# A change to a kernel

A Trainium2 kernel in raw Bass for eight cores. Each change is traced through the code before it is run; then its result is given, and at the end why.

## The inputs

From the reference program:

~~~python
D_MODEL = 1024
BATCH = 1
SEQ = 1024
DEPTH = 1
CHUNK = 64
Q_BLOCK = 128
EPS = 1e-6
A_HEADS = 8
A_HEAD_DIM = 64
A_Q_LORA = 256
A_KV_LORA = 256
IDX_HEADS = 8
IDX_DIM = 64
IDX_TOPK_MAX = 256
ATTN_SCALE = A_HEAD_DIM ** -0.5
IDX_SCALE = (IDX_HEADS * IDX_DIM) ** -0.5
B_HEADS = 4
B_HEAD_DIM = 128
B_QK = B_HEADS * B_HEAD_DIM
CONV_WIDTH = 4
REL_BUCKETS = 32
REL_MAX_DIST = 128
MEM_LEN = 256
X_HEADS = 4
X_HEAD_DIM = 128
P_HEADS = 8
N_KEYS = 128
N_EXPERTS = N_KEYS * N_KEYS
P_TOPK = 16
P_QDIM = 256
P_TOKEN_BLOCK = 128
COL_WIDTHS = (A_Q_LORA, A_KV_LORA, IDX_DIM, IDX_HEADS, B_QK, B_QK, B_QK, B_QK, B_HEADS, B_HEADS)
IN_COLS = sum(COL_WIDTHS)
MIX_WIDTH = A_HEADS * A_HEAD_DIM + B_HEADS * B_HEAD_DIM
kernel_name = 'hybrid_dsa_gdn_peer_block'
~~~

The reference program's inputs, by name, type and shape, before any split over the cores:

~~~text
x: float32 [1, 1024, 1024]
mem: float32 [1, 256, 1024]
g_mix: float32 [1, 1024]
w_in: float32 [1, 1024, 2640]
g_cq: float32 [1, 256]
g_ckv: float32 [1, 256]
g_kidx: float32 [1, 64]
w_uq: float32 [1, 256, 8, 64]
w_iq: float32 [1, 256, 8, 64]
w_uk: float32 [1, 256, 8, 64]
w_uv: float32 [1, 256, 8, 64]
rel_bias: float32 [32, 8]
conv_w: float32 [1, 4, 1536]
A_log: float32 [1, 4]
dt_bias: float32 [1, 4]
g_onorm: float32 [1, 128]
w_out: float32 [1, 1024, 1024]
g_cross: float32 [1, 1024]
g_mem: float32 [1, 1024]
wq_x: float32 [1, 1024, 4, 128]
wk_x: float32 [1, 1024, 4, 128]
wv_x: float32 [1, 1024, 4, 128]
wo_x: float32 [1, 4, 128, 1024]
g_ffn: float32 [1, 1024]
w_pq: float32 [1, 1024, 8, 256]
sub_keys: float32 [1, 8, 2, 128, 128]
u_emb: float32 [1, 16384, 1024]
v_emb: float32 [1, 16384, 1024]
g_final: float32 [1024]
~~~

## The kernel

This version passes the check below. Parts that the changes do not touch are left out, as marked.

~~~python
from contextlib import ExitStack, contextmanager
import math
import numpy as np
import concourse.bass as bass
from concourse import mybir
P = 128
CORES = 8
D_MODEL, SEQ = 1024, 1024
NT = SEQ // P
OWN = NT - 1
DK = D_MODEL // P
CHUNK = 64
EPS = 1e-6
A_HEADS, A_DIM, A_LORA = 8, 64, 256
IDX_HEADS, IDX_DIM, TOPK = 8, 64, 256
B_HEADS, B_DIM = 4, 128
B_QK = B_HEADS * B_DIM
CONV = 4
MEM, X_HEADS, X_DIM = 256, 4, 128
P_HEADS, N_KEYS, P_TOPK = 8, 128, 16
# ... lines 21 to 23 left out
NREL = 3 * P
COL_IDX = 2 * A_LORA
COL_QKV = COL_IDX + IDX_DIM + IDX_HEADS
COL_Z = COL_QKV + 3 * B_QK
# ... lines 28 to 49 left out
class Part:
    def __init__(self, nc, block):
        self.nc, self.block, self.sems = nc, block, []
    def signals(self, name, names):
        sems = {n: self.nc.alloc_semaphore(f"{name}_{n}") for n in names.split()}
        self.sems += list(sems.values())
        return sems
# ... lines 57 to 66 left out
    def then(self, ins):
        self.n += 1
        ins.then_inc(self.sem, 1)
        self.eng.wait_ge(self.sem, self.base + self.n)
# ... lines 71 to 77 left out
def after(eng, ends):
    for sem, value in ends:
        eng.wait_ge(sem, value)
def keep_busy(pe, bank, ident, n):
    for _ in range(n):
        pe.matmul(bank.rearrange("p (a n) -> p a n", n=P), lhsT=ident, rhs=bcast(ident, 1, 4), start=True, stop=True)
def product(pe, out, lhsT, rhs, chunks):
    for k in range(chunks):
        (lh, ll), (rh, rl) = lhsT(k), rhs(k)
        pe.matmul(out, lhsT=lh, rhs=rh, start=(k == 0), stop=False)
# ... lines 88 to 94 stand in the diff
    x_tiles = [OWN, *range(OWN)]
    tiles = [("x", t) for t in x_tiles] + [("mem", t) for t in range(MT)]
    N = len(tiles)
    place = {tile: n for n, tile in enumerate(tiles)}
    cols = lambda i: slice(i * W, (i + 1) * W)
    pieces = [("q", 0, w_in[:, :, 0:W]), ("z", 0, w_in[:, :, COL_Z:COL_Z + W]), ("k", 0, by_k("wk_x")[:, :, cols(0)]), ("k", 1, by_k("wk_x")[:, :, cols(1)]),
              ("v", 0, by_k("wv_x")[:, :, cols(0)]), ("z", 1, w_in[:, :, COL_Z + W:COL_Z + 2 * W]), ("v", 1, by_k("wv_x")[:, :, cols(1)])]
    jobs = [("lat", 0), ("lat", 1), ("lat", 2), ("lat", 3), ("piece", 0), ("lat", 4), ("lat", 5), ("piece", 1), ("lat", 6), ("lat", 7), *(("piece", j) for j in range(2, len(pieces)))]
    NJ, SLOTS = len(jobs), 4
    job_of = {job: i for i, job in enumerate(jobs)}
    HALF_K = DK // 2
    with ExitStack() as ctx:
        sb = lambda n, sh, dt=F32: ctx.enter_context(nc.sbuf_tensor(n, sh, dt))
        turned = [sb(f"in_turned{i}", [P, DK, P])[:, :, :] for i in range(NX - 1)] + [scales.rearrange("p (k n) -> p k n", k=DK)]
# ... lines 109 to 115 stand in the diff
        lat_weight, piece_weight = sb("in_lat_weight", [P, DK * N_LAT]), sb("in_weight", [P, DK * W])
        weight = [z[:, 0:DK * W].rearrange("p (k n) -> p k n", k=DK) for z in (piece_weight, lat_weight)]
        lat_weight = lat_weight[:, :].rearrange("p (k n) -> p k n", k=DK)
        low_, high_ = sb("in_low", [P, NW, DK, W], F32R), sb("in_high", [P, NW, DK, W], F32R)
# ... lines 120 to 126 stand in the diff
        half_k = lambda i: slice(i * HALF_K, (i + 1) * HALF_K)
        split_of = lambda n: tuple(half[:, :, toks(tiles[n][1])] for half in ((hT, hL) if tiles[n][0] == "x" else (memH, memL)))
        sum_of = lambda n: (psm[:, 0:1], psb[:, 0:1], psb[:, 512:513])[n % 3]
        is_k = [kind == "piece" and pieces[which][0] == "k" for kind, which in jobs]
        def wait_evac(eng, i):
            if is_k[i]:
                eng.wait_ge(s["k_evac"], sum(is_k[:i + 1]))
            else:
                eng.wait_ge(s["evac"], i + 1 - sum(is_k[:i + 1]))
        @block.sync
        def _(sp):
            def load_turned(n):
                kind, t = tiles[n]
                if n >= NX:
                    sp.wait_ge(s["lowed"], n - NX + 1)
                sp.dma_start(turned[n % NX], a[f"{kind}_turned"][t]).then_inc(s[f"turned_loaded{n % NX}"], 16)
            sp.dma_start(gain[:, :, :], a["g_in"]).then_inc(s["gain_loaded"], 16)
# ... lines 144 to 148 left out
            sp.dma_start(*loads[0]).then_inc(s["ident_loaded"], 16)
            for dst, src in loads[1:]:
                sp.dma_start(dst, src).then_inc(s["rest_loaded"], 16)
            sp.wait_ge(s["rest_loaded"], 16 * (len(loads) - 1))
        @block.gpsimd
        def _(pool):
            def load_piece(j):
                if j >= NW:
                    pool.wait_ge(s["piece_low"], j - NW + 1)
                elif j == 1:
                    pool.wait_ge(s["lat_low"], 2)
                pool.dma_start(weight[j % NW], pieces[j][2]).then_inc(s[f"piece_loaded{j % NW}"], 16)
            def invert(n):
                pool.wait_ge(s["meaned"], n + 1)
                pool.tensor_tensor(rinv[:, n:n + 1], rinv[:, n:n + 1], power[:, :], ALU.pow).then_inc(s["inverted"], 1)
            pool.memset(ones[:, :], 1.0)
            pool.memset(power[:, :], -0.5).then_inc(s["power_ready"], 1)
            pool.wait_ge(s["power_ready"], 1)
            pool.wait_ge(s["lat_high"], 2)
# ... lines 168 to 183 left out
        def _(pe):
            def spread(n, out):
                return pe.matmul(out, lhsT=rinv[:, n:n + 1].to_broadcast([P, P]), rhs=ident, start=True, stop=True)
            def sum_up(n):
                if n == 0:
                    pe.wait_ge(s["power_ready"], 1)
                else:
                    wait(pe, s["meaned"], n - 2)
                pe.wait_ge(s["reduced"], n + 1)
                pe.matmul(sum_of(n), lhsT=sums[:, n % NS], rhs=ones[:, :], start=True, stop=True).then_inc(s["summed"], 1)
            def latents(n, out):
                at = toks(tiles[n][1])
                pe.wait_ge(s["high"], n + 1)
                for k in range(DK):
                    if n == 0 and k % HALF_K == 0:
                        pe.wait_ge(s["lat_high"], k // HALF_K + 1)
                    pe.matmul(out, lhsT=hT[:, k, at], rhs=lat_high[:, k, :], start=(k == 0), stop=False)
                pe.wait_ge(s["lowed"], n + 1)
# ... lines 202 to 204 left out
                for k in range(DK):
                    if n == 0 and k % HALF_K == 0:
                        pe.wait_ge(s["lat_low"], k // HALF_K + 1)
                    last = pe.matmul(out, lhsT=hT[:, k, at], rhs=lat_low[:, k, :], start=False, stop=(k == DK - 1))
                return last
            def piece(j, out):
                kind, high, low = pieces[j][0], high_[:, j % NW], low_[:, j % NW]
# ... lines 212 to 220 left out
                pe.wait_ge(s["piece_high"], j + 1)
                if kind in "kv":
                    pe.wait_ge(s["lowed"], N)
# ... lines 224 to 226 left out
                for m in range(2 if kind in "kv" else 1):
# ... lines 228 to 230 left out
                    if m == 0 and kind == "k":
                        pe.wait_ge(s["piece_low"], j + 1)
                    for k in range(DK):
                        pe.matmul(part, lhsT=lhs_low(m)(k), rhs=rhs_high(m)(k), start=False, stop=False)
                    if m == 0 and kind != "k":
                        pe.wait_ge(s["piece_low"], j + 1)
# ... lines 237 to 239 left out
            for i, (kind, which) in enumerate(jobs):
# ... lines 241 to 243 left out
                if kind == "lat":
                    last = latents(which, slot[:, 0:N_LAT])
                else:
                    last = piece(which, slot)
                last.then_inc(s["mm"], 1)
                if i == job_of["piece", 2]:
                    pe.wait_ge(s["ident_loaded"], 16)
                    pe.wait_ge(s["inverted"], N)
                    for m in range(MT):
                        last = spread(place["mem", m], psm[:, toks(m)])
                    last.then_inc(s["mem_spread"], 1)
# ... lines 255 to 262 stand in the diff
            def squares(n):
                act.wait_ge(s[f"turned_loaded{n % NX}"], 16 * (n // NX + 1))
                if n >= 2:
                    act.wait_ge(s["reduced"], n - 1)
                act.activation(squares_[:, n % 2], turned[n % NX], ACT.Square).then_inc(s["squared"], 1)
            def lat_split(i):
                act.wait_ge(s[f"lat_loaded{i}"], 16)
                act.activation(lat_high[:, half_k(i), :], lat_weight[:, half_k(i), :], ACT.Copy).then_inc(s["lat_high"], 1)
            def piece_high(j):
                act.wait_ge(s[f"piece_loaded{j % NW}"], 16 * (j // NW + 1))
                if j >= NW:
                    act.wait_ge(s["mm"], job_of["piece", j - NW] + 1)
                act.activation(high_[:, j % NW], weight[j % NW], ACT.Copy).then_inc(s["piece_high"], 1)
            def high(n):
                act.wait_ge(s["gained"], n + 1)
                act.activation(split_of(n)[0], turned[n % NX], ACT.Copy).then_inc(s["high"], 1)
            def token_squares(src, scale, to):
                nonlocal squared
                if squared:
                    act.wait_ge(s["tok_squared"], squared)
                act.activation(tok_junk[:, 0:src.shape[1]], src, ACT.Square, scale=scale, accum_out=ssq[:, to:to + 1]).then_inc(s["tok_squared"], 1)
                squared += 1
            def latents_out(n):
                i, t = job_of["lat", n], tiles[n][1]
                act.wait_ge(s["mm"], i + 1)
                act.wait_ge(s["inverted"], n + 1)
                src, scale = psl[:, i % SLOTS, :], rinv[:, n:n + 1]
                token_squares(src[:, 0:A_LORA], scale, t)
                token_squares(src[:, L_IDX:L_W], scale, NT + 1 + t)
                act.activation(lat[:, t, :], src[:, 0:N_LAT], ACT.Copy, scale=scale).then_inc(s["evac"], 1)
            def piece_out(j):
                i, (kind, m, _) = job_of["piece", j], pieces[j]
                act.wait_ge(s["mm"], i + 1)
                src, own = psl[:, i % SLOTS, :], rinv[:, place["x", OWN]:place["x", OWN] + 1]
                if kind == "q":
                    token_squares(src[:, 0:A_LORA], own, NT)
                    act.activation(cq[:, :], src[:, 0:A_LORA], ACT.Copy, scale=own).then_inc(s["evac"], 1)
                elif kind == "z":
                    act.activation(zs[:, m * W:(m + 1) * W], src[:, 0:W], ACT.Silu, scale=own).then_inc(s["evac"], 1)
                else:
                    act.wait_ge(s["inverted"], N)
# ... lines 304 to 306 left out
                    last.then_inc(s["evac"], 1)
# ... lines 308 to 332 left out
            high(7)
            squares(8)
            piece_high(2)
            latents_out(5)
            high(8)
            squares(9)
            high(9)
            piece_high(3)
# ... lines 341 to 343 left out
            act.wait_ge(s["mem_spread"], 1)
            act.activation(mem_scales[:, :], psm[:, 0:MEM], ACT.Copy).then_inc(s["mem_scales"], 1)
            act.wait_ge(s["x_spread"], 1)
            act.activation(scales, psb[:, :], ACT.Copy)
            piece_high(4)
            piece_high(5)
            piece_high(6)
# ... lines 351 to 357 stand in the diff
            def gained(n):
                dve.wait_ge(s["squared"], n + 1)
                of = gain[:, 0 if tiles[n][0] == "x" else 1, :]
                dve.tensor_tensor(turned[n % NX], turned[n % NX], bcast(of, 2, P), ALU.mult).then_inc(s["gained"], 1)
            def reduced(n):
                if n >= NS:
                    dve.wait_ge(s["summed"], n - NS + 1)
                dve.tensor_reduce(sums[:, n % NS], squares_[:, n % 2].rearrange("p k n -> p n k"), AX.X, ALU.add).then_inc(s["reduced"], 1)
            def mean(n):
                dve.wait_ge(s["summed"], n + 1)
                dve.tensor_scalar(rinv[:, n:n + 1], sum_of(n), 1.0 / D_MODEL, EPS, ALU.mult, ALU.add).then_inc(s["meaned"], 1)
            def low(n):
                dve.wait_ge(s["high"], n + 1)
                high, low = split_of(n)
                dve.tensor_tensor(low, turned[n % NX], high.bitcast(F32), ALU.subtract).then_inc(s["lowed"], 1)
            def lat_split(i):
                dve.wait_ge(s["lat_high"], i + 1)
                dve.tensor_tensor(lat_low[:, half_k(i), :], lat_weight[:, half_k(i), :], lat_high[:, half_k(i), :].bitcast(F32), ALU.subtract).then_inc(s["lat_low"], 1)
            def piece_low(j):
                dve.wait_ge(s["piece_high"], j + 1)
                dve.tensor_tensor(low_[:, j % NW], weight[j % NW], high_[:, j % NW].bitcast(F32), ALU.subtract).then_inc(s["piece_low"], 1)
            def keys_out(j):
                i, m = job_of["piece", j], pieces[j][1]
                dve.wait_ge(s["mm"], i + 1)
                dve.wait_ge(s["mem_scales"], 1)
                dve.tensor_tensor(xkT[:, 2 * m:2 * m + 2, :], psl[:, i % SLOTS, :].rearrange("p (i n) -> p i n", i=2), bcast(mem_scales[:, :], 1, 2), ALU.mult).then_inc(s["k_evac"], 1)
            dve.memset(epst[:, :], EPS).then_inc(s["eps_ready"], 1)
            dve.wait_ge(s["gain_loaded"], 16)
# ... lines 386 to 414 left out
            piece_low(1)
            gained(7)
            reduced(7)
            low(7)
            mean(5)
            gained(8)
            reduced(8)
            low(8)
            mean(6)
            piece_low(2)
            gained(9)
            reduced(9)
            low(9)
            mean(7)
            piece_low(3)
            mean(8)
            mean(9)
            keys_out(2)
            piece_low(4)
# ... lines 434 to 440 stand in the diff
SMALLEST_NORMAL = 1.1754943508222875e-38
class Columns:
    def __init__(self, found):
        self.f = lambda c: found[:, c:c + 1]
        self.i = lambda c: found[:, c:c + 1].bitcast(I32)
def count_above(act, s, score, junk, col, n):
    wait(act, s["guessed"], n)
    act.activation(junk, score, ACT.Sign, bias=col.f(GUESS), accum_out=col.f(COUNT)).then_inc(s["counted"], 1)
def keep_bit(dve, order, s, col, bit, n, first=0):
# ... lines 450 to 460 left out
    if bit:
        dve.tensor_scalar(i(GUESS), i(FOUND), 1 << (bit - 1), None, ALU.bitwise_or).then_inc(s["guessed"], 1)
        dve.wait_ge(s["guessed"], n + first)
def select_top(dve, order, score, adm, col, counted, wide, done):
# ... lines 465 to 479 left out
    order.then(dve.tensor_scalar(counted[0], score, f(UPPER), 0.0, ALU.is_ge, ALU.add, accum_out=f(COUNT)))
# ... lines 481 to 484 left out
    order.then(dve.tensor_scalar(counted[1], score, f(LOWER), 0.0, ALU.is_gt, ALU.add, accum_out=f(COUNT)))
# ... lines 486 to 495 left out
    dve.scalar_tensor_tensor(score, wide[0], MASKED, adm, ALU.mult, ALU.min).then_inc(done, 1)
# ... lines 497 to 503 left out
def project_delta(nc, part, a, hT, hL, scales, wc, nat, qn, ident, score, found, before):
# ... lines 505 to 510 left out
    normed = [kind != "v" for kind, _ in chunks]
    normed_to = lambda c: sum(normed[:c + 1])
    plain_to = lambda c: c + 1 - normed_to(c)
    NORMED = sum(normed)
# ... lines 515 to 519 left out
    with ExitStack() as ctx:
        sb = lambda n, sh, dt=F32: ctx.enter_context(nc.sbuf_tensor(n, sh, dt))
# ... lines 522 to 524 left out
        ssq, rinv = (sb(f"pj_{n}", [P, NORMED, NT]) for n in ("ssq", "rinv"))
        cw, power, junk = sb("pj_cw", [P, CH, CONV]), sb("pj_power", [P, NT]), sb("pj_junk", [P, SEQ])
        psn = ctx.enter_context(nc.psum_tensor("pj_psn", [P, 2, 1024], F32))
        pst = ctx.enter_context(nc.psum_tensor("pj_pst", [P, 2, 1024], F32))
# ... lines 529 to 549 left out
        def _(sp):
            after(sp, before)
# ... lines 552 to 556 left out
        def _(pe):
            after(pe, before)
            def to_token_major(c):
                if c >= 2:
                    wait_staged(pe, c - 2)
                for i, part in enumerate(parts_of(c)):
                    pe.wait_ge(s["silu_done"], parts_to(c) + i + 1)
# ... lines 564 to 570 stand in the diff
                    pe.wait_ge(s["conv_done"], parts_to(c - 1))
                for i, part in enumerate(parts_of(c)):
                    cols = slice(SEQ - QT, SEQ) if is_q[c] else part
                    out = psn[:, c % 2, part.start:part.start + cols.stop - cols.start]
                    for k in range(DK):
                        pe.matmul(out, lhsT=wch[:, c % 2, k, :], rhs=hT[:, k, cols], start=(k == 0), stop=False)
                        pe.matmul(out, lhsT=wch[:, c % 2, k, :], rhs=hL[:, k, cols], start=False, stop=False)
                    if i == 0:
                        wait_low(pe, c)
                    for k in range(DK):
                        last = pe.matmul(out, lhsT=wcl[:, c % 2, k, :], rhs=hT[:, k, cols], start=False, stop=(k == DK - 1))
# ... lines 582 to 587 left out
            keep_busy(pe, psn[:, 0, 0:512], ident, 2)
        @block.scalar
        def _(act):
# ... lines 591 to 596 left out
            def token_major_out(c):
                src = pst[:, c % 2, :].rearrange("p (t n) -> p t n", t=NT)
                if normed[c]:
                    wait(act, s["squared"], normed_to(c) - 1)
# ... lines 601 to 608 left out
                if normed[c]:
                    last.then_inc(s["squared"], 1)
            def last_tap(c, i):
# ... lines 612 to 616 left out
                act.activation(conv[:, c % 2, part], psn[:, c % 2, src], ACT.Copy, scale=cw[:, place[c], CONV - 1:CONV]).then_inc(s["tap_done"], 1)
# ... lines 618 to 645 left out
        def _(pool):
# ... lines 647 to 649 left out
            def invert(c):
                if normed[c]:
                    r, n = normed_to(c) - 1, tiles_of(c)
                    pool.wait_ge(s["squared"], r + 1)
                    order.then(pool.tensor_scalar(rinv[:, r, 0:n], ssq[:, r, 0:n], 1.0, EPS, ALU.mult, ALU.add))
                    pool.tensor_tensor(rinv[:, r, 0:n], rinv[:, r, 0:n], power[:, 0:n], ALU.pow).then_inc(s["inverted"], 1)
# ... lines 656 to 662 left out
        def _(dve):
# ... lines 664 to 667 left out
            def stage_out(c):
# ... lines 669 to 672 left out
                dve.wait_ge(s["inverted"], r + 1)
                if is_q[c]:
                    dve.tensor_scalar(qn[:, chunks[c][1], :], src[:, 0], rinv[:, r, 0:1], B_DIM ** -0.5, ALU.mult, ALU.mult).then_inc(s["key_staged"], 1)
                else:
                    dve.tensor_tensor(nat[:, :, chunks[c][1], :], src, bcast(rinv[:, r, :], 2, P), ALU.mult).then_inc(s["key_staged"], 1)
            def scale(c, i):
# ... lines 679 to 681 left out
                dve.tensor_tensor(out, out, scales[:, tokens], ALU.mult).then_inc(s["scaled"], 1)
# ... lines 683 to 686 left out
            for c in range(CH):
                for i, part in enumerate(parts_of(c)):
# ... lines 689 to 695 left out
                    for tap in reversed(range(CONV - 1)):
# ... lines 697 to 699 left out
                        else:
                            first = max(part.start, back)
# ... lines 702 to 717 left out
def shape_constants():
# ... lines 719 to 722 left out
    tri = np.stack([same & j_le_i, same, even, ~even], 1)
    row, col = i[:, None] % CHUNK, np.arange(CHUNK)[None, :]
    first_level = (row // SQUARE == col // SQUARE) & (row // SUB % 2 == 1) & (col // SUB % 2 == 0)
    rel = np.arange(NREL) - (NEAR - 1)
# ... lines 727 to 731 left out
    relhot = (b == bucket[None, :]).astype(np.float32) - (b == half - 1).astype(np.float32)
    f = lambda z: np.ascontiguousarray(z).astype(np.float32)
    return {
        "ident": f(np.eye(P)), "flip": f(np.eye(P)[::-1]), "tri": f(tri),
# ... lines 736 to 738 left out
        "submask": f(row // SUB == col // SUB),
        "subeye": f(np.broadcast_to(np.eye(SUB).reshape(1, -1), (P, SUB * SUB))),
        "relhot": f(relhot), "iota": f(np.broadcast_to(i[None, :], (P, P))),
    }
def admissible(core):
    m = np.zeros((P, SEQ), np.float32)
# ... lines 745 to 767 stand in the diff
        banks += [(lambda t, j=j: cq[:, j * P:(j + 1) * P], (0,), j, cqT[:, j, :]) for j in range(2)]
        banks += [(lambda t, j=j: lat[:, t, j * P:(j + 1) * P], range(half * 4, half * 4 + 4), 2 + j, latT[:, j, half * 512:(half + 1) * 512]) for half in range(2) for j in range(2)]
        wcol = lambda n, m: (lambda k: w[n][:, k, m * P:(m + 1) * P])
        jobs = [("w_iq", wcol("w_iq", m), lambda k: cqT[:, k, :], P, qiT[:, m, :], 1.0, 4) for m in range(4)]
        hcol = lambda n, h: (lambda k: w[n][:, k, h * A_DIM:(h + 1) * A_DIM])
        jobs += [("w_uq", wcol("w_uq", m), lambda k: cqT[:, k, :], P, None, A_DIM ** -0.5, 4) for m in range(A_HEADS // 2)]
        index_from = len(jobs)
        jobs += [("w_uk", hcol("w_uk", h), None, 512, keysT[:, h, :], 1.0, 8) for h in range(A_HEADS)]
        nj = len(jobs)
        early_bank = lambda i: 1 + i % (USED - 1)
        PAIRS = IDX_HEADS // 2
        pair_bank = lambda pair: 4 * (pair % 2)
        late_bank = lambda i: (i - index_from) % 3
# ... lines 781 to 791 stand in the diff
            sp.dma_start(a["bias_rows"], rowb[:, :]).then_inc(s["bias_stored"], 16)
            for dst, src in early:
                sp.dma_start(dst, src).then_inc(s["early_loaded"], 16)
            sp.wait_ge(s["evac"], index_from)
            by_pair = qT[:, :, :].rearrange("p (m two) n -> p m two n", two=2)
            for half in range(2):
                here, there = (slice(r * A_DIM, (r + 1) * A_DIM) for r in (half, 1 - half))
                sp.dma_start(by_pair[there, :, half], by_pair[here, :, half]).then_inc(s["queries_copied"], 16)
            sp.wait_ge(s["bias_stored"], 16)
            sp.wait_ge(s["early_loaded"], 16 * len(early))
            sp.wait_ge(s["queries_copied"], 32)
# ... lines 803 to 811 stand in the diff
            def gates():
                act.activation(beta[:, :, :], lat[:, :, L_B:L_B + B], ACT.Sigmoid).then_inc(s["beta_ready"], 1)
                act.wait_ge(s["rows_loaded"], 32)
                act.activation(alog[:, :], alog[:, :], ACT.Exp).then_inc(s["alog_done"], 1)
                act.wait_ge(s["dt_added"], 1)
                act.activation(size[:, :, :], gate[:, :, :], ACT.Abs).then_inc(s["abs_done"], 1)
                act.wait_ge(s["abs_done"], 1)
                act.activation(soft[:, :, :], size[:, :, :], ACT.Exp, scale=-1.0).then_inc(s["negexp_done"], 1)
# ... lines 820 to 830 left out
            for h in range(H):
                act.wait_ge(s["index_mm"], h // 2 + 1)
                if h >= 3:
                    act.wait_ge(s["relu_used"], h - 2)
                at = pair_bank(h // 2) + 2 * (h % 2)
                act.activation(dots_[:, h % 3, :], ps[:, at:at + 2, :].rearrange("p a n -> p (a n)"), ACT.Relu).then_inc(s["relu_done"], 1)
                if h % 2:
                    next(steps, None)
            for i in range(index_from, nj):
                name, lhsT, rhs, width, out, scale, needs = jobs[i]
                act.wait_ge(s["proj_mm"], i + 1)
                act.activation(out, ps[:, late_bank(i), 0:width], ACT.Copy, scale=scale).then_inc(s["evac"], 1)
                n = i - index_from - 1
                if 0 <= n < BITS_FIRST:
                    if n == 0:
                        act.wait_ge(s["relu_used"], H)
# ... lines 847 to 856 stand in the diff
                for b, t in enumerate(tiles):
                    last = pe.transpose(ps[:, i % USED, b * P:(b + 1) * P], src(t), consts["ident"])
                last.then_inc(s["transposed"], 1)
            def job(i):
                name, lhsT, rhs, width, out, scale, needs = jobs[i]
                pe.wait_ge(s[name], 16)
                bank = early_bank(i) if i < index_from else late_bank(i)
                if i < index_from:
                    pe.wait_ge(s["lat_ready"], max(needs, bank + 1))
                if i >= index_from + 3:
                    pe.wait_ge(s["evac"], i - 2)
                elif USED - 1 <= i < index_from:
                    pe.wait_ge(s["evac"], i - USED + 2)
                if name != "w_uk":
                    for k in range(2):
                        last = pe.matmul(ps[:, bank, 0:width], lhsT=lhsT(k), rhs=rhs(k), start=(k == 0), stop=(k == 1))
                else:
                    for k in range(2):
                        for half in range(2):
                            moving = latT[:, k, half * 512:(half + 1) * 512]
                            last = pe.matmul(ps[half * A_DIM:(half + 1) * A_DIM, bank, 0:width], lhsT=lhsT(k), rhs=moving, start=(k == 0), stop=(k == 1))
                last.then_inc(s["proj_mm"], 1)
            for i in range(index_from):
                job(i)
            pe.wait_ge(s["evac"], index_from)
            pe.wait_ge(s["lat_ready"], len(banks))
            pe.wait_ge(s["bias_ready"], 1)
            for pair in range(PAIRS):
                if pair >= 2:
                    pe.wait_ge(s["relu_done"], 2 * (pair - 1))
                for c in range(2):
                    for h in (2 * pair, 2 * pair + 1):
                        last = pe.matmul(ps[:, pair_bank(pair) + 2 * (h % 2) + c, :], lhsT=qiT[rows_of(h), pair, :], rhs=idxT[rows_of(h), c * 512:(c + 1) * 512], start=True, stop=True)
                last.then_inc(s["index_mm"], 1)
            pe.wait_ge(s["relu_done"], 2 * (PAIRS - 1))
            pe.wait_ge(s["tri_loaded"], 16)
            pe.wait_ge(s["gate_ready"], 1)
            for i in range(4):
                last = pe.matmul(ps[:, 3, i * 32:(i + 1) * 32], lhsT=tri[:, i, :], rhs=gate[:, :, :].rearrange("p t h -> p (t h)"), start=True, stop=True)
            last.then_inc(s["sums_mm"], 1)
# ... lines 897 to 913 stand in the diff
            last.then_inc(s["normed"], 1)
# ... lines 915 to 920 stand in the diff
            dve.tensor_tensor(gate[:, :, :], lat[:, :, L_A:L_A + B], row(dtb), ALU.add).then_inc(s["dt_added"], 1)
            def evac(i):
                name, lhsT, rhs, width, out, scale, needs = jobs[i]
                dve.wait_ge(s["proj_mm"], i + 1)
                if name == "w_uq":
                    for half in range(2):
                        r = slice(half * A_DIM, (half + 1) * A_DIM)
                        last = dve.tensor_scalar(qT[r, 2 * (i - 4) + half, :], ps[r, early_bank(i), 0:width], scale, None, ALU.mult)
                    last.then_inc(s["evac"], 1)
                else:
                    dve.tensor_scalar(out, ps[:, early_bank(i), 0:width], scale, None, ALU.mult).then_inc(s["evac"], 1)
# ... lines 932 to 957 left out
            dve.wait_ge(s["adm_loaded"], 16)
            for h in range(H):
                dve.wait_ge(s["relu_done"], h + 1)
                dve.scalar_tensor_tensor(score, dots_[:, h % 3, :], widx[:, h:h + 1], score if h else adm, ALU.mult, ALU.add).then_inc(s["relu_used"], 1)
                dve.wait_ge(s["relu_used"], h + 1)
# ... lines 963 to 966 left out
def mixers(nc, part, a, heads, gatings, nat, qn, zs, score, found, adm, mix, spare, consts, late):
    H, B, W4 = A_HEADS, B_HEADS, B_HEADS * P
    LAG = 0
    keysT, qT, latT, w_uv, v = heads
    beta, g, eg, etail, dch, beg = gatings
    ident, dmask, lev = (consts[n] for n in ("ident", "dmask", "lev"))
    with ExitStack() as ctx:
        sb = lambda n, sh, dt=F32: ctx.enter_context(nc.sbuf_tensor(n, sh, dt))
# ... lines 975 to 1002 left out
        ps = ctx.enter_context(nc.psum_tensor("mx_ps", [P, 8, 512], F32))
# ... lines 1004 to 1027 left out
        def _(sp):
            sp.dma_start(shifted.rearrange("p (h c) -> p h c", h=H), bass.AP(a["bias_rows"].tensor, 0, [[1, P], [NREL, H], [1, NEAR]])).then_inc(s["shifted_loaded"], 16)
# ... lines 1030 to 1041 left out
            sp.wait_ge(s["dots_mm"], H)
# ... lines 1043 to 1045 left out
        def _(pe):
# ... lines 1047 to 1052 left out
            def k_transposed(t):
# ... lines 1054 to 1057 left out
                in_chunks(lambda h, c: row_bank[t % 2][chunk(c), h], lambda h, c: g[chunk(c), t, h:h + 1].to_broadcast([CHUNK, CHUNK]), lambda h, c: ident[chunk(c), chunk(c)]).then_inc(s["row_mm"], 1)
# ... lines 1059 to 1080 left out
            flip(3).then_inc(s["bias_mm"], 1)
            pe.wait_ge(s["intra_ready"], 1)
            in_chunks(lambda h, c: narrow(4 + c)[places(h, c), h // 2], lambda h, c: intra[chunk(c), h, :], lambda h, c: ident[chunk(c), chunk(c)]).then_inc(s["intraT_mm"], 1)
# ... lines 1084 to 1200 left out
                if weighed:
                    if (i - LAG) % 2 == 0:
                        weigh_values((i - LAG) // 2 - 1)
                if merged:
                    chunk_uw(i)
            pe.wait_ge(s["outT_ready"], H // 2)
# ... lines 1207 to 1213 stand in the diff
                act.wait_ge(s["k_mm"], t + 1)
                if t >= 2:
                    act.wait_ge(s["kk_mm"], t - 1)
                act.activation(kT_[:, t % 2], bank[4], ACT.Copy).then_inc(s["kT_ready"], 1)
                act.wait_ge(s["dexp_ready"], t + 1)
                act.activation(decay[:, t % 2], decay[:, t % 2], ACT.Exp).then_inc(s["decay_ready"], 1)
# ... lines 1220 to 1222 left out
            act.wait_ge(s["bias_mm"], 1)
# ... lines 1224 to 1244 left out
            for i in range(STEPS):
# ... lines 1246 to 1253 left out
                if weighed:
                    act.wait_ge(s["max_ready"], n + 1)
                    act.activation(logit[n % 2][:, :], logit[n % 2][:, :], ACT.Exp, bias=nmax[:, n:n + 1], accum_out=rsum[:, n:n + 1]).then_inc(s["exp_done"], 1)
# ... lines 1257 to 1280 left out
        def _(pool):
# ... lines 1282 to 1316 left out
            pool.wait_ge(s["bias_mm"], 1)
# ... lines 1318 to 1345 left out
        def _(dve):
# ... lines 1347 to 1415 left out
            def logits(h):
# ... lines 1417 to 1419 left out
                dve.tensor_tensor(logit[h % 2][:, :], psS, score, ALU.add).then_inc(s["logit_done"], 1)
# ... lines 1421 to 1444 left out
            dve.wait_ge(s["exp_done"], H)
# ... lines 1446 to 1449 left out
            dve.tensor_tensor(mix[:, 0:W4].rearrange("p (h d) -> p h d", h=H), ps[:, 2, :].rearrange("p (h d) -> p h d", h=H), bcast(ainv[:, :], 2, A_DIM), ALU.mult).then_inc(s["mixed"], 1)
# ... lines 1451 to 1455 left out
def cross_attention(nc, part, mix, x, w, ident, first, first_loaded, late, late_loaded, wq, wo, kT, v, gain_cross, gain_ffn, places, outT, squares_out, half_before, before):
    H, SCALE = X_HEADS, X_DIM ** -0.5
    HALF_K = DK // 2
    with ExitStack() as ctx:
        sb = lambda n, sh: ctx.enter_context(nc.sbuf_tensor(f"ca_{n}", sh, F32))
# ... lines 1461 to 1466 left out
        largest, nmax, rsum, rinv = (sb(n, [P, H]) for n in ("largest", "nmax", "rsum", "rinv"))
        ssq, scale, power = sb("ssq", [P, 2]), sb("scale", [P, 1]), sb("power", [P, 1])
        ps = ctx.enter_context(nc.psum_tensor("ca_ps", [P, 8, 512], F32))
# ... lines 1470 to 1560 left out
        def _(dve):
# ... lines 1562 to 1581 left out
            dve.tensor_scalar(nmax[:, :], largest[:, :], scale[:, 0:1], None, ALU.mult).then_inc(s["max_ready"], 1)
            for h in range(H):
                dve.wait_ge(s["exp_done"], h + 1)
                order.then(dve.reciprocal(rinv[:, h:h + 1], rsum[:, h:h + 1]))
                dve.tensor_scalar(prob[:, h, :], prob[:, h, :], rinv[:, h:h + 1], None, ALU.mult).then_inc(s["prob_ready"], 1)
# ... lines 1587 to 1594 left out
def experts(nc, part, a, x, hT, squares, gain_row, w_pq, keys, consts, final_gain, out, stored, late_loaded, late_count, half_before, before):
    H, K, W = P_HEADS, P_TOPK, 8
    NC = K + (W - 1) * W + (K - W)
    LAST, HALF_K = NC - (K - W), DK // 2
    SLOTS, NB, PARTS_AT = H * K, 9, (0, 5)
    NORM_STEPS = 1 + 2 * 3
    FIRST = (0, 1, 3)
    ident, iota = consts["ident"], consts["iota"]
    with ExitStack() as ctx:
        sb = lambda n, sh, dt=F32: ctx.enter_context(nc.sbuf_tensor(n, sh, dt))
        hrow = sb("ex_hrow", [P, D_MODEL])
        qT, sc = sb("ex_qT", [P, 2, 2, P]), sb("ex_sc", [P, 2, 2, N_KEYS])
# ... lines 1607 to 1616 left out
        ssq, rinv, power = sb("ex_ssq", [P, 2]), sb("ex_rinv", [P, 2]), sb("ex_power", [P, 1])
# ... lines 1618 to 1635 left out
        def _(pool):
# ... lines 1637 to 1648 left out
            pool.wait_ge(s["squared"], 2)
# ... lines 1650 to 1681 left out
        def _(act):
            after(act, before)
            def route(h):
# ... lines 1685 to 1687 left out
                act.activation(qT[:, h % 2].rearrange("p i n -> p (i n)"), psq[:, h % 2, 0:2 * P], ACT.Copy).then_inc(s["q_ready"], 1)
# ... lines 1689 to 1694 left out
                act.activation(gate[:, h, :], best[:, :], ACT.Exp, bias=nbest[:, :], scale=rinv_x, accum_out=gsum[:, h:h + 1]).then_inc(s["exp_done"], 1)
            def slot(n):
# ... lines 1697 to 1702 left out
                act.activation(weight[:, at], act_[:, at], ACT.Copy, scale=gate[:, n // K, n % K:n % K + 1]).then_inc(s["weighed"], 1)
# ... lines 1704 to 1708 left out
                act.activation(diag[:, n % 2, :], ident, ACT.Copy, scale=weight[:, at]).then_inc(s["diag_ready"], 1)
            by_heads(route, slot)
            for half in range(2):
                act.wait_ge(s["y_added"], half + 1)
                act.activation(half_of(junk[:, 0, :], half), half_of(x, half), ACT.Square, accum_out=ssq[:, half:half + 1]).then_inc(s["squared"], 1)
            act.wait_ge(s["gained"], 2)
            act.wait_ge(s["norm_step"], NORM_STEPS)
            act.activation(half_of(y, 1), half_of(y, 1), ACT.Copy, scale=rinv_y).then_inc(s["y_ready"], 1)
# ... lines 1717 to 1719 left out
        def _(dve):
# ... lines 1721 to 1790 left out
            for half in range(2):
                dve.wait_ge(s["y_added"], half + 1)
                dve.tensor_tensor(half_of(y, half), half_of(x, half), half_of(final_gain, half), ALU.mult).then_inc(s["gained"], 1)
            dve.wait_ge(s["gained"], 1)
# ... lines 1795 to 1802 left out
CONSTANTS = ("ident", "flip", "relhot", "iota", "dmask", "lev", "submask", "subeye", "block_rows")
GAINS = {"g_cross": DK, "g_ffn": DK, "g_lat": 5}
def hybrid_block(nc, a, out):
    whole = lambda t: t[tuple(slice(None) for _ in t.shape)]
    by_k = lambda n: a[n].rearrange("(k p) c -> p k c", p=P)
    stored, wo_loaded, late_loaded = (nc.alloc_semaphore(n) for n in ("output_stored", "wo_loaded", "late_loaded"))
    with ExitStack() as ctx:
        def sb(stack, name, shape, dt=F32, side="left"):
            return stack.enter_context(nc.sbuf_tensor(name, shape, dt, side=side))
        small = {n: sb(ctx, f"c_{n}", list(a[f"c_{n}"].shape)) for n in CONSTANTS}
        small |= {n: sb(ctx, f"s_{n}", [P, w]) for n, w in GAINS.items()}
        stream, xkT, xv = sb(ctx, "stream", [P, 1, D_MODEL]), sb(ctx, "xkT", [P, X_HEADS, MEM]), sb(ctx, "xv", [P, MEM // P, 512])
        consts = {n: whole(t) for n, t in small.items()}
        ident = consts["ident"]
        with ExitStack() as front:
            zs = sb(front, "zs", [P, B_QK])
            gatings = [sb(front, n, [P, NT, B_HEADS]) for n in ("beta", "g", "eg", "etail")] + [sb(front, "dch", [P, 2, NT, B_HEADS]), sb(front, "beg", [P, NT, B_HEADS])]
            with part(nc) as first, ExitStack() as normed:
                hT, hL = sb(normed, "mixT", [P, DK, SEQ], F32R, "right"), sb(normed, "mixL", [P, DK, SEQ], F32R, "right")
# ... lines 1822 to 1837 stand in the diff
            v = sb(front, "v", [P, NT, 512])
            w_out = nat[:, :, :, :].rearrange("p k h n -> p k (h n)")
            wq, wo = keysT[:, :, :], v[:, :, :].rearrange("p (h t) c -> p h (t c)", h=X_HEADS)
            second = ctx.enter_context(part(nc))
            half_over, over = mixers(nc, second, a, (keysT, qT, latT, w_uv, v), gatings, nat, qn, whole(zs), whole(score), whole(found), whole(adm), mix, whole(wc), consts,
                   ((wq, by_k("wq_x")), [(w_out[:, k, :], by_k("w_out")[:, k, :]) for k in range(DK)]))
            right = lambda n, sh: sb(ctx, n, sh, side="right")
            gain_ffn, gain_final = right("gain_ffn", [P, D_MODEL]), right("gain_final", [P, D_MODEL])
            w_pq, keys = right("w_pq", [P, DK, 2 * P_HEADS * P]), right("sub_keys", [P, 2 * P_HEADS, N_KEYS])
            hT, squares = right("own_hT", [P, DK, P]), right("ffn_squares", [P, 2])
            late = [(whole(gain_ffn), a["g_ffn_row"].partition_broadcast(P)), (whole(gain_final), a["g_final"].partition_broadcast(P)), (whole(keys), a["sub_keys"])]
            late += [(w_pq[:, k, :], by_k("w_pq")[:, k, :]) for k in range(DK)]
            half_over, over = cross_attention(nc, second, whole(mix), stream[:, 0], w_out, ident, (wo, a["wo_x"].rearrange("(h p) c -> p h c", p=P)), wo_loaded, late, late_loaded,
                            wq, wo, xkT, xv, consts["g_cross"], consts["g_ffn"], (wc, latT, w_uv), hT, squares, half_over, over)
        experts(nc, second, a, stream[:, 0], hT, squares, whole(gain_ffn), w_pq, keys, consts, whole(gain_final), out, stored, late_loaded, len(late), half_over, over)
def kernel(**inputs):
    import concourse.bacc as bacc
    from concourse.bass_utils import run_bass_kernel_spmd
    g = {n: np.asarray(v) for n, v in inputs.items()}
# ... lines 1857 to 1859 left out
    shared = {
# ... lines 1861 to 1863 left out
        "g_lat": np.stack([*g["g_cq"][0].reshape(2, P), *g["g_ckv"][0].reshape(2, P), np.tile(g["g_kidx"][0], 2)], 1),
# ... lines 1865 to 1889 left out
~~~

## The check

Each version is built for the chip and then run in the instruction-level simulator with its race detector on. The run must end, and the outputs must be finite and agree with the reference within bounds. A version can fail by a data race, a semaphore race, a deadlock, NaN or inf, wrong values, a read of memory that it has not written, or a refusal by the build. The simulator fills memory that was never written with NaN and refuses most reads of bytes that still belong to an earlier tile.

## Change 1, to the kernel above

~~~diff
--- before.py
+++ after.py
@@ -88,7 +88,7 @@
         pe.matmul(out, lhsT=lh, rhs=rl, start=False, stop=False)
         last = pe.matmul(out, lhsT=ll, rhs=rh, start=False, stop=(k == chunks - 1))
     return last
-def inputs(nc, part, a, hT, hL, lat, cq, ssq, zs, xkT, xv, ident, scales, loads):
+def inputs(nc, part, a, hT, hL, lat, cq, ssq, roots, zs, xkT, xv, ident, scales, loads):
     w_in = a["w_in"].rearrange("(k p) c -> p k c", p=P)
     by_k = lambda n: a[n].rearrange("(k p) c -> p k c", p=P)
     MT, NX, NW, NS, W = MEM // P, 3, 2, 4, 256
@@ -109,7 +109,7 @@
         squares_, sums = sb("in_squares", [P, 2, DK, P]), sb("in_sums", [P, NS, P])
         tok_junk, gain = sb("in_tok_junk", [P, A_LORA]), sb("in_gain", [P, 2, DK])
         rinv, power, ones = sb("in_rinv", [P, N]), sb("in_power", [P, 1]), sb("in_ones", [P, 1])
-        root, epst = sb("in_root", [P, 1]), sb("in_eps", [P, 1])
+        epst = sb("in_eps", [P, 1])
         mem_scales = sb("in_mem_scales", [P, MEM])
         memH, memL = sb("in_memH", [P, DK, MEM], F32R), sb("in_memL", [P, DK, MEM], F32R)
         lat_low, lat_high = sb("in_lat_low", [P, DK, N_LAT], F32R), sb("in_lat_high", [P, DK, N_LAT], F32R)
@@ -120,7 +120,7 @@
         psl = ctx.enter_context(nc.psum_tensor("in_psl", [P, SLOTS, 512], F32))
         psb = ctx.enter_context(nc.psum_tensor("in_psb", [P, SEQ], F32))
         psm = ctx.enter_context(nc.psum_tensor("in_psm", [P, 512], F32))
-        s = part.signals("inputs", "gain_loaded ident_loaded rest_loaded eps_ready power_ready squared reduced summed meaned inverted x_spread mem_spread mem_scales gained high lowed tok_squared mm evac k_evac lat_loaded0 lat_loaded1 lat_high lat_low piece_high piece_low "
+        s = part.signals("inputs", "gain_loaded ident_loaded rest_loaded eps_ready power_ready squared reduced summed meaned inverted x_spread mem_spread mem_scales gained high lowed tok_squared mm evac k_evac rooted lat_loaded0 lat_loaded1 lat_high lat_low piece_high piece_low "
             + " ".join(f"turned_loaded{i}" for i in range(NX)) + " " + " ".join(f"piece_loaded{i}" for i in range(NW)))
         block = part.block
         toks = lambda t: slice(t * P, (t + 1) * P)
@@ -255,8 +255,6 @@
                     for t in range(NT):
                         last = spread(place["x", t], psb[:, toks(t)])
                     last.then_inc(s["x_spread"], 1)
-            pe.wait_ge(s["mem_scales"], 1)
-            keep_busy(pe, psm[:, :], ident, 2)
         @block.scalar
         def _(act):
             squared = 0
@@ -351,7 +349,9 @@
             piece_out(4)
             piece_out(5)
             act.wait_ge(s["eps_ready"], 1)
-            act.activation(root[:, :], epst[:, :], ACT.Sqrt)
+            act.wait_ge(s["tok_squared"], squared)
+            act.activation(roots[:, 0:NT + 1], ssq[:, 0:NT + 1], ACT.Sqrt, bias=epst[:, 0:1], scale=1.0 / A_LORA)
+            act.activation(roots[:, NT + 1:], ssq[:, NT + 1:], ACT.Sqrt, bias=epst[:, 0:1], scale=1.0 / IDX_DIM).then_inc(s["rooted"], 1)
             piece_out(6)
         @block.vector
         def _(dve):
@@ -434,7 +434,10 @@
             keys_out(3)
             piece_low(5)
             piece_low(6)
-        return [(s["mm"], NJ), (s["evac"], NJ - sum(is_k)), (s["piece_low"], len(pieces)), (s["inverted"], N), (s["ident_loaded"], 16), (s["rest_loaded"], 16 * (len(loads) - 1))]
+        products, loaded = [(s["mm"], job_of["lat", NT - 1] + 1)], [(s["ident_loaded"], 16), (s["rest_loaded"], 16 * (len(loads) - 1))]
+        latents_over, most_over = [*products, (s["rooted"], 1)], [(s["evac"], NJ - sum(is_k) - 1), *loaded]
+        over = [(s["mm"], NJ), (s["evac"], NJ - sum(is_k)), (s["piece_low"], len(pieces)), (s["inverted"], N), *loaded]
+        return [*products, (s["piece_low"], len(pieces) - 1)], latents_over, most_over, over
 GUESS, COUNT, SIDE, BOUND, FOUND, KEEP, SIGN, NEXT, LOW, HIGH, UPPER, LOWER, NEED = range(13)
 FOUND_COLS = 16
 AT_LEAST = 2 * TOPK - SEQ - 0.5
@@ -564,7 +567,6 @@
                     for at in range(part.start, part.stop, P):
                         last = pe.transpose(pst[:, c % 2, at:at + P], conv[:, c % 2, at:at + P], ident)
                     last.then_inc(s["nat_done"], 1)
-            keep_busy(pe, pst[:, 0, 0:512], ident, 2)
             for c in range(CH):
                 pe.wait_ge(s["wc_high"], c + 1)
                 if c >= 2:
@@ -745,23 +747,23 @@
     m[:, :(CORES - 1 - core) * P] = INADMISSIBLE
     m[:CHUNK, SEQ - CHUNK:] = INADMISSIBLE
     return m
-def prepare(nc, part, a, lat, cq, ssq, relb, gains, consts, tri, adm, keysT, qT, latT, score, found, gatings, early, before):
+def prepare(nc, part, a, lat, cq, roots, relb, gains, consts, tri, adm, keysT, qT, latT, score, found, gatings, early, before):
     beta, g, eg, etail, dch, beg = gatings
+    pieces_before, latents_before, most_before, before = before
     H, B, col = IDX_HEADS, B_HEADS, Columns(found)
     with ExitStack() as ctx:
         sb = lambda n, sh, dt=F32: ctx.enter_context(nc.sbuf_tensor(n, sh, dt))
+        keys, rinv, widx = sb("sp_keys", [P, NT, 2, IDX_DIM]), sb("sp_rinv", [P, 2 * NT + 1]), sb("sp_widx", [P, H])
         w = {n: sb(f"sp_{n}", [P, 2, 512]) for n in ("w_iq", "w_uq", "w_uk")}
         cqT = sb("sp_cqT", [P, 2, P])
-        keys, idxT, qiT = sb("sp_keys", [P, NT, 2, IDX_DIM]), sb("sp_idxT", [P, SEQ]), sb("sp_qiT", [P, 4, P])
+        idxT, qiT = sb("sp_idxT", [P, SEQ]), sb("sp_qiT", [P, 4, P])
         dots_ = sb("sp_dots", [P, 3, SEQ])
-        root, rinv, epst = (sb(f"sp_{n}", [P, 2 * NT + 1]) for n in ("root", "rinv", "eps"))
         rowb = sb("sp_rowb", [A_HEADS, NREL])
-        widx = sb("sp_widx", [P, H])
         dtb, alog = sb("sp_dtb", [P, B]), sb("sp_alog", [P, B])
         size, soft, gate, sums = sb("sp_size", [P, NT, B]), sb("sp_soft", [P, NT, B]), sb("sp_gate", [P, NT, B]), sb("sp_sums", [P, 4, NT, B])
         ps = ctx.enter_context(nc.psum_tensor("sp_ps", [P, 8, 512], F32))
         USED = 7
-        s = part.signals("prepare", "queries_copied w_iq w_uq w_uk early_loaded tri_loaded adm_loaded bias_mm bias_ready bias_stored eps_ready rooted vorder normed transposed lat_ready proj_mm evac index_mm relu_done relu_used "
+        s = part.signals("prepare", "queries_copied w_iq w_uq w_uk early_loaded tri_loaded adm_loaded bias_mm bias_ready bias_stored vorder normed transposed lat_ready proj_mm evac index_mm relu_done relu_used "
             "guessed counted rows_loaded dt_added abs_done negexp_done plus_one_done log_done alog_done soft_ready gate_ready sums_mm sums_ready tail_ready exps_done beta_ready")
         block = part.block
         banks = [(lambda t: keys[:, t].rearrange("p a d -> p (a d)"), range(half * 4, half * 4 + 4), 4, idxT[:, half * 512:(half + 1) * 512]) for half in range(2)]
@@ -781,11 +783,12 @@
         rows_of = lambda h: slice(h % 2 * IDX_DIM, (h % 2 + 1) * IDX_DIM)
         @block.sync
         def _(sp):
+            after(sp, pieces_before)
+            for n in ("w_iq", "w_uq", "w_uk"):
+                sp.dma_start(w[n][:, :, :], a[n].rearrange("(k p) c -> p k c", p=P)).then_inc(s[n], 16)
             after(sp, before)
             sp.dma_start(dtb[:, :], a["dt_bias"].partition_broadcast(P)).then_inc(s["rows_loaded"], 16)
             sp.dma_start(alog[:, :], a["A_log"].partition_broadcast(P)).then_inc(s["rows_loaded"], 16)
-            for n in ("w_iq", "w_uq", "w_uk"):
-                sp.dma_start(w[n][:, :, :], a[n].rearrange("(k p) c -> p k c", p=P)).then_inc(s[n], 16)
             sp.dma_start(adm, a["adm"]).then_inc(s["adm_loaded"], 16)
             sp.dma_start(tri[:, :, :], a["c_tri"]).then_inc(s["tri_loaded"], 16)
             sp.wait_ge(s["bias_ready"], 1)
@@ -803,9 +806,6 @@
         @block.scalar
         def _(act):
             after(act, before)
-            act.wait_ge(s["eps_ready"], 1)
-            act.activation(root[:, 0:NT + 1], ssq[:, 0:NT + 1], ACT.Sqrt, bias=epst[:, 0:1], scale=1.0 / A_LORA)
-            act.activation(root[:, NT + 1:], ssq[:, NT + 1:], ACT.Sqrt, bias=epst[:, 0:1], scale=1.0 / IDX_DIM).then_inc(s["rooted"], 1)
             for i, (src, tiles, gain, out) in enumerate(banks):
                 act.wait_ge(s["transposed"], i + 1)
                 act.activation(out, ps[:, i % USED, 0:len(tiles) * P], ACT.Copy, scale=gains[:, gain:gain + 1]).then_inc(s["lat_ready"], 1)
@@ -847,10 +847,11 @@
                     count_above(act, s, score, dots_[:, 0, :], col, n + 1)
         @block.tensor
         def _(pe):
-            after(pe, before)
-            pe.matmul(ps[0:A_HEADS, USED, 0:NREL], lhsT=relb[:, :], rhs=consts["relhot"], start=True, stop=True).then_inc(s["bias_mm"], 1)
-            keep_busy(pe, ps[:, USED - 1, :], consts["ident"], 2)
+            after(pe, most_before)
             for i, (src, tiles, gain, out) in enumerate(banks):
+                if i == 2:
+                    pe.matmul(ps[0:A_HEADS, USED, 0:NREL], lhsT=relb[:, :], rhs=consts["relhot"], start=True, stop=True).then_inc(s["bias_mm"], 1)
+                    after(pe, before)
                 pe.wait_ge(s["normed"], max(1, i // 2))
                 if i >= USED:
                     pe.wait_ge(s["lat_ready"], i - USED + 1)
@@ -897,17 +898,15 @@
             for i in range(index_from, nj):
                 job(i)
             pe.wait_ge(s["relu_done"], H)
-            keep_busy(pe, ps[:, 5, :], consts["ident"], 4)
+            keep_busy(pe, ps[:, 5, :], consts["ident"], 2)
         @block.vector
         def _(dve):
-            after(dve, before)
             order = Order(dve, s["vorder"])
             row = lambda r: bcast(r[:, :], 1, NT)
-            dve.memset(epst[:, :], EPS).then_inc(s["eps_ready"], 1)
+            after(dve, latents_before)
             dve.memset(col.f(GUESS), 0.0).then_inc(s["guessed"], 1)
             dve.tensor_scalar(widx[:, :], lat[:, OWN, L_W:L_A], (IDX_HEADS * IDX_DIM) ** -0.5, None, ALU.mult)
-            dve.wait_ge(s["rooted"], 1)
-            order.then(dve.reciprocal(rinv[:, :], root[:, :]))
+            order.then(dve.reciprocal(rinv[:, :], roots[:, :]))
             dve.tensor_scalar(cq[:, :], cq[:, :], rinv[:, NT:NT + 1], None, ALU.mult)
             for twice in range(2):
                 last = dve.tensor_tensor(keys[:, :, twice, :], lat[:, :, L_IDX:L_W], bcast(rinv[:, NT + 1:], 2, IDX_DIM), ALU.mult)
@@ -915,6 +914,7 @@
             for half in range(2):
                 ts = slice(half * 4, half * 4 + 4)
                 dve.tensor_tensor(lat[:, ts, 0:A_LORA], lat[:, ts, 0:A_LORA], bcast(rinv[:, ts], 2, A_LORA), ALU.mult).then_inc(s["normed"], 1)
+            after(dve, before)
             dve.wait_ge(s["bias_mm"], 1)
             dve.tensor_copy(rowb[:, :], ps[0:A_HEADS, USED, 0:NREL]).then_inc(s["bias_ready"], 1)
             dve.wait_ge(s["rows_loaded"], 32)
@@ -1207,7 +1207,7 @@
             for pair in range(H // 2):
                 last = pe.transpose(bank[2][:, pair], outT[:, pair, :], ident)
             last.then_inc(s["out_turned"], 1)
-            keep_busy(pe, ps[:, 5, :], ident, 3)
+            keep_busy(pe, ps[:, 5, :], ident, 1)
         @block.scalar
         def _(act):
             for t in range(NT):
@@ -1822,16 +1822,17 @@
                 scales = sb(normed, "scales", [P, SEQ], side="right")
                 with ExitStack() as latents:
                     lat, cq, ssq = sb(latents, "lat", [P, NT, N_LAT], side="right"), sb(latents, "cq", [P, A_LORA], side="right"), sb(latents, "lat_ssq", [P, 2 * NT + 1], side="right")
+                    roots = sb(latents, "lat_roots", [P, 2 * NT + 1], side="right")
                     relb = sb(latents, "rel_bias_sb", [REL_BUCKETS, A_HEADS], side="right")
                     loads = [(whole(t), a[f"c_{n}" if n in CONSTANTS else n]) for n, t in small.items()] + [(stream[:, 0, :], a["x"][OWN * P:, :]), (relb[:, :], a["rel_bias"])]
-                    over = inputs(nc, first, a, hT, hL, lat, cq, ssq, whole(zs), xkT, xv, ident, whole(scales), loads)
+                    over = inputs(nc, first, a, hT, hL, lat, cq, ssq, whole(roots), whole(zs), xkT, xv, ident, whole(scales), loads)
                     score, found = sb(front, "score", [P, SEQ]), sb(front, "found", [P, FOUND_COLS])
                     adm = mix = sb(front, "mix", [P, D_MODEL])
                     keysT, qT = sb(front, "keysT", [P, A_HEADS, SEQ // 2]), sb(front, "qT", [P, A_HEADS, P])
                     wc = sb(front, "wc", [P, 2, DK, P])
                     latT, w_uv = sb(front, "latT", [P, 2, SEQ]), sb(front, "w_uv", [P, 2, 512])
                     with nc.sbuf_tensor("c_tri", [P, 4, P], F32) as tri:
-                        over = prepare(nc, first, a, lat, cq, ssq, relb, consts["g_lat"], consts, tri, whole(adm), keysT, qT, latT, whole(score), whole(found), gatings,
+                        over = prepare(nc, first, a, lat, cq, whole(roots), relb, consts["g_lat"], consts, tri, whole(adm), keysT, qT, latT, whole(score), whole(found), gatings,
                                 [(wc[:, c], by_k("w_in")[:, :, delta_columns(c)]) for c in range(2)] + [(whole(w_uv), by_k("w_uv"))], over)
                 nat, qn = sb(front, "nat", [P, NT, 2 * B_HEADS, P]), sb(front, "qn", [P, B_HEADS, P])
                 project_delta(nc, first, a, hT, hL, whole(scales), wc, nat, qn, ident, whole(score), whole(found), over)
~~~

### Trace

1. Hunks in order.
- `inputs` gains `roots`, drops `root` (4 B) and adds semaphore `rooted`.
- The end of PE in `inputs` loses `wait_ge(mem_scales)` and `keep_busy` on `psm`.
- ACT writes `roots` from `ssq` with two Sqrt before `piece_out(6)`.
- `inputs` returns four wait lists.
- `project_delta` loses a `keep_busy` on `pst`.
- `prepare` moves `keys`, `rinv`, `widx` ahead of the `w_*` tiles and drops `root`, `epst` and two semaphores.
- SP loads `w_iq`, `w_uq`, `w_uk` after `pieces_before`; PE starts after `most_before`; DVE starts after `latents_before`.
- Two `keep_busy` counts shrink.
- `lat_roots` [P,17] is allocated on the right.

2. Job numbers. `jobs` gives lat0-3 = 0-3, piece0 = 4, lat4,5 = 5,6, piece1 = 7, lat6,7 = 8,9, pieces 2..6 = 10..14. NJ = 15, and the k pieces are 2 and 3. So `products` is mm >= 10, `pieces_before` adds piece_low >= 6, `most_before` has evac >= 15-2-1 = 12, and `over` has mm 15, evac 13, piece_low 7.

3. Addresses, since `prepare` reuses the left memory that `inputs` gave up. The lines that define N_LAT are left out; the uses (256 latent, 64 index, 8 weights, 4 + 4 gates) give 336. From a common base, rounding small tiles to 32 B:
- turned0 0, turned1 4096, squares_ 8192, sums 16384, tok_junk 18432, the small tiles to about 19680, mem_scales to 20704, memH to 28896, memL to 37088.
- lat_low to 47840, lat_high to 58592, lat_weight to 69344, piece_weight to 77536, low_ to 93920, high_ to 110304.

The new users:
- score 0, found 4096, mix 4160, keysT 8256, qT 24640, wc 28736, latT 36928, w_uv 45120, tri 49216.
- keys 51264, rinv 55360, widx 55456, w_iq 55488, w_uq 59584, w_uk 63680-67776, then cqT, idxT, qiT, dots_, rowb.

4. Do the early weight DMAs hit live bytes? w_iq covers the tail of lat_high and the head of lat_weight; w_uq and w_uk lie in lat_weight, whose first 8192 B are `weight[1]`. lat_high is last read by PE in job 9, covered by mm >= 10. `weight[1]` holds pieces 1, 3, 5. `piece_low(5)` waits `piece_high` 6 and is the sixth increment, so ACT and DVE are both finished with it at piece_low >= 6. Piece 6 sits in `weight[0]` = piece_weight from 69344, while w_uk ends at 67776: 1568 B clear. The lat_weight reads by `lat_split` precede, because job 0 waits lat_high 2 and lat_low 2. Each weight has its own semaphore, and PE's `job` waits 16 on it. Disjoint or ordered.

5. Early DVE writes. The memset of GUESS hits `found` at 4096, inside turned1, which serves tiles 1, 4, 7. `low(7)` waits high 8, `gained(7)` waits squared 8, and `latents(7)` on PE waits lowed 8 before it feeds mm = 10. So ACT's reads, and DVE's own, are finished through mm >= 10. `widx`, `rinv` and `keys` span 51264-55488, wholly in lat_high; PE's reads are under mm >= 10 and DVE's `lat_split` reads under job 0's lat_low wait. The pending `piece_low(6)` touches piece_weight, low_ and high_ only. No overlap.

6. Early DVE reads. Is `lat` written before `lat[:, OWN, L_W:L_A]` is read, although `latents_before` names no evac? `rooted` is raised by an ACT instruction issued after all eight `latents_out` copies, since evac is counted in job order and `piece_out(4)` and `piece_out(5)` come first. The Trainium skill's PSUM page calls the ScalarE queue strict FIFO and says an engine-attached increment fires on completion. `piece_out(5)`, which needs mm 14, also lies between, so the copies are over. `cq` (job 4) follows the same path.

7. `roots`. Its first Sqrt has no increment; the second, behind it on ACT, raises `rooted`. Inputs: ssq has 17 columns; `squared` is 8*2 + 1 = 17 when that line is traced, and ACT waits for all 17. `epst` is [P,1], written by DVE's memset and awaited through `eps_ready`. Columns 0:9 use A_LORA and 9:17 IDX_DIM, matching `to = t`, NT and NT+1+t. `reciprocal` reads all 17, and `order.then` closes the read-after-write into `cq` and `keys`.

8. PSUM on PE. psl is banks 0-3, psb 4-5, psm 6; the new ps spans 0-7. Before `after(pe, before)`, PE writes bank 0 (i=0), bank 1 (i=1) and bank 7 (the relb product). Slot 0 was last job 12 and slot 1 job 13: v0 and z1, evacuated at evac >= 12 (8 lat, q, z, v0, z1). Piece 6 is in slot 2, bank 2, so ACT may still read that without meeting PE. Bank 7 belongs to no `inputs` tensor. From i=2 on, every list of `over` holds.

9. Operands of these PE steps. `ident`, `relhot` and `relb` are under the loaded waits kept in `most_before`. Transposes 0 and 1 read `keys` behind normed >= 1, raised by the second of the two keys writes; i=2,3 read `cq`, scaled before keys. i=4 needs normed 2, i=6 needs 3: the two lat halves.

10. Removed blocks. The mem_scales wait guarded only the deleted write of psm. The next writer of bank 6 is i=6, after evac 13; ACT's psm and psb copies precede `piece_out(4)` on the same FIFO, so they are finished. No code reads what any `keep_busy` wrote, so the shorter counts lose no data.

11. Can it lock? SP waits on mm and piece_low after its `inputs` loads are issued. ACT reaches `rooted` from its own squares and earlier evacuations, then `piece_out(6)` needs mm 15, which PE raises before `most_before`. DVE has issued `piece_low(6)` before waiting. DVE's normed 1..3 precede `after(dve, before)`; PE needs only normed 1 and its own start to raise `bias_mm`. ACT then raises lat_ready for i=7. No cycle.

12. Does an output written after `before` move early? rowb (87232, in low_) is written after `after(dve, before)`. idxT in piece_weight, cqT and latT are written by ACT after `after(act, before)`. dtb, alog, adm and tri stay behind `after(sp, before)`.

13. Space. Right side +68 B, left -4 B in `inputs`; `prepare` shrinks. The shapes of dmask, lev and block_rows are left out, so no total can be formed; growth is under 100 B.

14. Weighing. No fault follows from the printed lines. The riskiest access is the DMA of w_uq and w_uk into `weight[1]` while piece 6 is live; `(s["piece_low"], len(pieces) - 1)` together with the two-slot parity of `weight` closes it. Next are the transposes into banks 0 and 1, closed by evac >= 12. The remaining doubt is layout in unseen lines and the small space growth. The forecast is a pass.

Verdict before the run: it passes the check (chance of passing: 88 in 100).

### Result

The version passed the check.

## Why change 1 passed

A near version failed with a data race:

~~~text
RaceCondition: Single-core race (core 0)
WRITE(sp_w_iq) without proper synchronization with prior op WRITE(in_lat_weight) that updates inputs_piece_loaded1 to 32, but this WRITE only waited on inputs_piece_loaded1 >= 16. Both are SDMA packets (numbered per (queue, engine) ring, over the whole run, in the order their producers registered them): prior is packets on SWDGE queue 0 (qPoolDynamic) engines 0,1,2,3,4,5,6,7,8,9,10,11,12,13,14,15 (#3 on engine 0); current is packets on HWDGE queue of SP (qSPDynamicHW) engines 0,1,2,3,4,5,6,7,8,9,10,11,12,13,14,15 (#27 on engine 0): different DMA queues, and nothing but a waited semaphore order [cut]
[cut]
~~~

From that version to this one:

~~~diff
--- before.py
+++ after.py
@@ -438,5 +438,5 @@
         latents_over, most_over = [*products, (s["rooted"], 1)], [(s["evac"], NJ - sum(is_k) - 1), *loaded]
         over = [(s["mm"], NJ), (s["evac"], NJ - sum(is_k)), (s["piece_low"], len(pieces)), (s["inverted"], N), *loaded]
-        return products, latents_over, most_over, over
+        return [*products, (s["piece_low"], len(pieces) - 1)], latents_over, most_over, over
 GUESS, COUNT, SIDE, BOUND, FOUND, KEEP, SIGN, NEXT, LOW, HIGH, UPPER, LOWER, NEED = range(13)
 FOUND_COLS = 16
@@ -750,5 +750,5 @@
 def prepare(nc, part, a, lat, cq, roots, relb, gains, consts, tri, adm, keysT, qT, latT, score, found, gatings, early, before):
     beta, g, eg, etail, dch, beg = gatings
-    products_before, latents_before, most_before, before = before
+    pieces_before, latents_before, most_before, before = before
     H, B, col = IDX_HEADS, B_HEADS, Columns(found)
     with ExitStack() as ctx:
@@ -784,10 +784,8 @@
         @block.sync
         def _(sp):
-            load = lambda n: sp.dma_start(w[n][:, :, :], a[n].rearrange("(k p) c -> p k c", p=P)).then_inc(s[n], 16)
-            after(sp, products_before)
-            load("w_iq")
+            after(sp, pieces_before)
+            for n in ("w_iq", "w_uq", "w_uk"):
+                sp.dma_start(w[n][:, :, :], a[n].rearrange("(k p) c -> p k c", p=P)).then_inc(s[n], 16)
             after(sp, before)
-            load("w_uq")
-            load("w_uk")
             sp.dma_start(dtb[:, :], a["dt_bias"].partition_broadcast(P)).then_inc(s["rows_loaded"], 16)
             sp.dma_start(alog[:, :], a["A_log"].partition_broadcast(P)).then_inc(s["rows_loaded"], 16)
~~~

The riskiest access is the early load of `w_iq`, `w_uq`, `w_uk` into the SBUF that `inputs` released. `weight[1]` is the first 8192 B of `in_lat_weight`, and pieces 1, 3 and 5 pass through it. On the trace's layout, which takes 336 latent columns, `w_iq` covers its first 992 B, with `w_uq` and `w_uk` behind.

`after(sp, pieces_before)` carries `(s["piece_low"], len(pieces) - 1)`, a wait for 6. The sixth increment comes from `piece_low(5)`; it waits for `piece_high` 6, and ACT raised that after `piece_loaded1` reached 48. Loads, ACT reads and DVE reads of the slot are therefore over; piece 6 is in the other buffer.

In the near version `load("w_iq")` waited only on `products`, mm >= 10. Job 7 is piece 1, so that proves `piece_loaded1` >= 16 and nothing about piece 3. The message names exactly this: WRITE(sp_w_iq) against the WRITE(in_lat_weight) that raises the semaphore to 32. Those DMAs sit on the Pool and SP queues. The deciding rule, that only a waited semaphore orders different queues, is in the message, and the Trainium skill's DMA page agrees. `load("w_uq")` and `load("w_uk")` stood behind `after(sp, before)` there. Harm from the near version on a chip is likely: not run.

The trace in hindsight. The forecast was right, and step 4 decided it: it tied `weight[1]` to pieces 1, 3, 5 and closed it with `piece_low` >= 6. Step 12 is false in "idxT in piece_weight": on the trace's own layout idxT spans 68800 to 72896, so its first 544 B lie in lat_weight, which ends at 69344; it is still written behind `after(act, before)`. Step 14 names only w_uq and w_uk, while step 4 also had w_iq, the tile the near run raced on. Step 3 inferred N_LAT = 336 from its uses, since the lines that define it are left out; the message confirms that w_iq meets in_lat_weight. The result settles the space doubt of step 13 and the layout doubt of step 14.

To carry over. When a load into reused SBUF is moved earlier, list every later refill of the old buffer and check that the wait covers the last refill and its readers, not merely the matmuls counted so far.
